# A change to a kernel

A Trainium2 kernel in raw Bass. Each change is traced through the code before it is run; then its result is given, and at the end why.

## The inputs

From the reference program:

~~~python
D_MODEL = 1024
BATCH = 1
SEQ = 1024
DEPTH = 2
DEC_BATCH = 8
DEC_SEQ = 1
PAST_LEN = 8192
PAGE_SIZE = 128
N_META = 16
CHUNK = 64
N_MIXERS = 2
N_GLA_LAYERS = (DEPTH + 1) // 2
N_SSD_LAYERS = DEPTH // 2
NORM_EPS = 1e-6
GLA_HEADS = 4
GLA_DK = D_MODEL // 2
GLA_DV = D_MODEL
GLA_HK = GLA_DK // GLA_HEADS
GLA_HV = GLA_DV // GLA_HEADS
GLA_RANK = 16
GLA_TAU = 16.0
GLA_IN = 2 * GLA_DK + 2 * GLA_DV + GLA_RANK
SSD_EXPAND = 2
SSD_DINNER = SSD_EXPAND * D_MODEL
SSD_HEADDIM = 64
SSD_HEADS = SSD_DINNER // SSD_HEADDIM
SSD_GROUPS = 4
SSD_HPG = SSD_HEADS // SSD_GROUPS
SSD_STATE = 128
SSD_CONV = 4
SSD_CONV_DIM = SSD_DINNER + 2 * SSD_GROUPS * SSD_STATE
SSD_IN = SSD_DINNER + SSD_CONV_DIM + SSD_HEADS
kernel_name = "hybrid_gla_ssd_meta_decoder_step"
_drawn_inputs = setup_inputs
def setup_inputs(seed: int = 0) -> dict:
    key = jax.random.key(seed)
    ks = jax.random.split(key, 24)
    f32 = jnp.float32
    nrm = lambda k, shape, s: jax.random.normal(k, shape, f32) * s
    dt0 = jnp.exp(jax.random.uniform(ks[17], (N_SSD_LAYERS, SSD_HEADS), f32,
                                     np.log(1e-3).astype(np.float32), np.log(1e-1).astype(np.float32)))
    return {
        "x_prompt": nrm(ks[0], (BATCH, SEQ, D_MODEL), 1.0),
        "x_sample": nrm(ks[1], (DEC_BATCH, DEC_SEQ, D_MODEL), 1.0),
        "state_gla": nrm(ks[2], (N_GLA_LAYERS, DEC_BATCH, GLA_HEADS, GLA_HK, GLA_HV), 0.1),
        "state_ssm": nrm(ks[3], (N_SSD_LAYERS, DEC_BATCH, SSD_HEADS, SSD_HEADDIM, SSD_STATE), 0.1),
        "state_conv": nrm(ks[4], (N_SSD_LAYERS, DEC_BATCH, SSD_CONV - 1, SSD_CONV_DIM), 1.0),
        "meta_tokens": nrm(ks[5], (N_META, D_MODEL), 1.0),
        "pre_norm": 1.0 + nrm(ks[6], (DEPTH, D_MODEL), 0.02),
        "post_norm": 1.0 + nrm(ks[7], (DEPTH, D_MODEL), 0.02),
        "gla_w_in": nrm(ks[8], (N_GLA_LAYERS, D_MODEL, GLA_IN), D_MODEL ** -0.5),
        "gla_w_gate_up": nrm(ks[9], (N_GLA_LAYERS, GLA_RANK, GLA_DK), GLA_RANK ** -0.5),
        "gla_b_gate": nrm(ks[10], (N_GLA_LAYERS, GLA_DK), 0.1),
        "gla_w_norm": 1.0 + nrm(ks[11], (N_GLA_LAYERS, GLA_DV), 0.02),
        "gla_w_out": nrm(ks[12], (N_GLA_LAYERS, GLA_DV, D_MODEL), GLA_DV ** -0.5),
        "ssd_w_in": nrm(ks[13], (N_SSD_LAYERS, D_MODEL, SSD_IN), D_MODEL ** -0.5),
        "ssd_conv_w": nrm(ks[14], (N_SSD_LAYERS, SSD_CONV, SSD_CONV_DIM), SSD_CONV ** -0.5),
        "ssd_conv_b": nrm(ks[15], (N_SSD_LAYERS, SSD_CONV_DIM), 0.02),
        "ssd_dt_bias": dt0 + jnp.log(-jnp.expm1(-dt0)),
        "ssd_a_log": jnp.log(jax.random.uniform(ks[18], (N_SSD_LAYERS, SSD_HEADS), f32, 1.0, 16.0)),
        "ssd_d_skip": 1.0 + nrm(ks[19], (N_SSD_LAYERS, SSD_HEADS), 0.1),
        "ssd_w_norm": 1.0 + nrm(ks[20], (N_SSD_LAYERS, SSD_DINNER), 0.02),
        "ssd_w_out": nrm(ks[21], (N_SSD_LAYERS, SSD_DINNER, D_MODEL), SSD_DINNER ** -0.5),
    }
def setup_inputs(seed=0):
    import zlib
    import numpy as np
    out = dict(_drawn_inputs(seed))
    spreads = {}
    factors = {}
    for name, (base, spread) in spreads.items():
        noise = np.random.default_rng([zlib.crc32(name.encode()), seed]).standard_normal(out[name].shape)
        drawn = base * np.exp(spread * noise) if base else spread * noise
        out[name] = __import__('jax').numpy.asarray(drawn.astype(out[name].dtype))
    for name, factor in factors.items():
        out[name] = (out[name] * factor).astype(out[name].dtype)
    return out
~~~

## The kernel

This version passes the check below. Parts that the changes do not touch are left out, as marked.

~~~python
from contextlib import ExitStack
from dataclasses import dataclass
import concourse.bass as bass
from concourse import mybir
F32 = mybir.dt.float32
F32R = mybir.dt.float32r
I32 = mybir.dt.int32
ALU = mybir.AluOpType
ACT = mybir.ActivationFunctionType
P = 128
D = 1024
KT = D // P
NS = 8
NM = 16
SEQ = 1024
C0 = NS + NM
T = C0 + SEQ
STEPS = 1 + SEQ // P
EPS = 1e-6
U = 4
# ... lines 21 to 24 left out
SH = 32
# ... lines 26 to 36 left out
GROUP_STEPS = [list(range(5)), list(range(5, STEPS))]
# ... lines 38 to 41 left out
UNITS = [(L, G, u) for L in range(2) for G in range(2) for u in range(U)]
EVENTS = [(u, s) for G in range(2) for u in range(U) for s in GROUP_STEPS[G]]
def step_cols(s):
    return (0, C0) if s == 0 else (C0 + P * (s - 1), P)
def group_of(s):
    return 0 if s < 5 else 1
def ev(u, s):
    return 5 * u + s if s < 5 else 5 * U + 4 * u + s - 5
# ... lines 50 to 70 left out
class Plan:
# ... lines 72 to 75 left out
        for L, G, u in UNITS:
# ... lines 77 to 85 left out
        self.at = (0, 0)
        self.fill_in(self.skeleton())
    def unit(self, L, G, u):
# ... lines 89 to 93 left out
        if u == 0:
            steps, b = GROUP_STEPS[G], len(pieces)
# ... lines 96 to 116 left out
        if L == 0:
# ... lines 118 to 120 left out
            for j in range(TILES[0]):
                tile(j, "gated" if j >= 4 else "plain")
                if u == 0 and j < U:
                    for g in groups:
                        pieces.append(Piece("head", L, G, u, j, g))
        else:
            for j in range(TILES[1]):
                tile(j, "conv" if j < 6 else "gated")
                if u == 0 and j == 2:
                    pieces.append(Piece("sizes", L, G, u, -1, 0))
                    if G == 0:
                        pieces.append(Piece("columns", L, G, u, -1, 0))
                if G == 1 and j >= 7:
                    pieces.append(Piece("tail", L, G, u, j - 7, 0))
    def before(self, i, tasks):
        self.early.setdefault(max(i, 0), []).extend(tasks)
    def skeleton(self):
        tasks = []
        def stage(L, name, e, first_only=False):
            if 0 <= e < len(EVENTS):
                u, s = EVENTS[e]
                if name.startswith("r_"):
                    if u == U - 1 and not (name == "r_in" and L == 1 and s in GROUP_STEPS[1]):
                        tasks.append((name, L, s))
                elif name == "load":
                    k = UNITS.index((L, group_of(s), u))
                    if s == GROUP_STEPS[group_of(s)][0]:
                        tasks.append(("mark", k))
                    tasks.append(("load", L, u, s))
                    if (L, u, s) == (1, U - 1, GROUP_STEPS[1][2]):
                        tasks.extend(("r_in", L, q) for q in GROUP_STEPS[1])
                else:
                    tasks.append((name, L, u, s))
        gla = [("distance", 1), ("keys", 0), ("levels", 0), ("decay", 1), ("turn", -1), ("fill", 0.5), ("load", 2),
               ("fill", 0.5), ("samples", 0.4), ("state", 0), ("fill", 0.5), ("attend", 0), ("scale", 1),
               ("products", -1), ("weight", 0, 0), ("values", 1), ("square", 0), ("r_add", -2), ("r_in", -1),
               ("fill", 0.5), ("lows",), ("fill", 0.5), ("weight", 1, 0), ("r_square", -1), ("r_out", -2),
               ("fill", 0.5), ("lows",)]
        ssd = [("decay_first", 1), ("samples", 0.8), ("decay_last", 1), ("scan", 0), ("fill", 0.5), ("lows",),
               ("weight", 3, 1), ("fill", 0.5), ("gates", 0), ("load", 2), ("lows",), ("fill", 0.3), ("norm", 0),
               ("inputs", 1), ("products_late", -1), ("weight", 0, 0), ("fill", 0.5), ("lows",), ("fill", 0.5),
               ("products_first", -1), ("turn", 0), ("square", 0), ("weight", 1, 0), ("r_add", -2), ("r_in", -1),
               ("fill", 0.3), ("lows",), ("weight", 2, 0), ("fill", 0.3), ("r_square", -1), ("r_out", -2), ("fill", 0.3)]
        start = [(0, ("load", 0)), (0, ("load", 1)), (0, ("values", 0)), (0, ("distance", 0)), (0, ("decay", 0)),
                 (0, ("scale", 0))]
        between = [(0, ("turn", 0)), ("fill", 0.5), (0, ("products", 0)), (1, ("load", 0)), (1, ("load", 1)),
                   (0, ("r_add", -1)), (0, ("r_out", -1)), (0, ("r_in", 0)), ("fill", 0.8), (0, ("r_square", 0)),
                   (1, ("decay", 0)), ("fill", 0.5), (1, ("inputs", 0)), ("fill", 0.8), (0, ("r_add", 0)),
                   (0, ("r_out", 0)), ("fill", 0.7)]
        end = [(1, ("products", 0)), (1, ("r_add", -1)), (1, ("r_out", -1)), (1, ("r_in", 0)), (1, ("r_square", 0)),
               (1, ("r_add", 0)), (1, ("r_out", 0))]
# ... lines 172 to 179 left out
        for L, steps in enumerate((gla, ssd)):
            for e, (u, s) in enumerate(EVENTS):
                G = group_of(s)
                group = GROUP_STEPS[G]
                share = 0.4 if s == 0 else 1.0
                for name, *at in steps:
                    if name == "fill":
                        tasks.append(("fill", at[0] * share))
                    elif name == "samples":
                        if s == 0:
                            if L == 1:
                                tasks.append(("meta", u))
# ... lines 192 to 212 left out
                if L == 1 and ((G, u, s) == (0, U - 1, 2) or (G == 1 and u < U - 1 and s == group[0])):
# ... lines 214 to 267 left out
        self.at = (i, p + 1) if p + 1 < piece.parts else (i + 1, 0)
# ... lines 269 to 281 left out
    def fill_in(self, tasks):
        marks = [i for i, t in enumerate(tasks) if t[0] == "mark"]
        assert [tasks[i][1] for i in marks] == list(range(len(UNITS)))
        for i, task in enumerate(tasks):
            if task[0] == "mark":
                self.pieces_to(self.goal(task[1]))
                if task[1] + 1 < len(UNITS):
                    end = marks[task[1] + 1]
                    room = sum(t[1] for t in tasks[i:end] if t[0] == "fill")
                    base = self.spent(self.at)
                    rate = (self.goal(task[1] + 1) - base) / room
                    filled = 0.0
                else:
                    rate = 0.0
            elif task[0] == "fill":
                if rate:
                    filled += task[1]
                    self.pieces_to(base + rate * filled)
            elif task[0] == "weight":
                self.high(("out", task[1]))
            elif task[0] == "lows":
                self.low_now()
            else:
                self.order.append(task)
def hybrid_kernel(nc, x_prompt, x_sample, state_gla, state_ssm, state_conv, meta_tokens, pre_norm,
                  post_norm, gla_w_in, gla_w_gate_up, gla_b_gate, gla_w_norm, gla_w_out, ssd_w_in,
                  ssd_conv_w, ssd_conv_b, ssd_dt_bias, ssd_a_log, ssd_d_skip, ssd_w_norm, ssd_w_out,
# ... lines 309 to 315 stand in the diff
             w_in=(gla_w_in[0], ssd_w_in[0]), w_out=(gla_w_out[0], ssd_w_out[0]), w_up=gla_w_gate_up[0],
             state_gla=state_gla, gla_prompt=gla_prompt, gla_sample=gla_sample, state_ssm=state_ssm,
             ssm_prompt=ssm_prompt, ssm_sample=ssm_sample, state_conv=state_conv, conv_prompt=conv_prompt,
             conv_sample=conv_sample, gla_w_norm=gla_w_norm, ssd_w_norm=ssd_w_norm, gla_b_gate=gla_b_gate,
             conv_w=ssd_conv_w, conv_b=ssd_conv_b, dt_bias=ssd_dt_bias, a_log=ssd_a_log, d_skip=ssd_d_skip)
    plan = Plan()
    with ExitStack() as top:
        def holder(stack, prefix):
            def sb(name, shape, dt=F32):
                return stack.enter_context(nc.sbuf_tensor(prefix + name, shape, dt))
            return sb
        sb = holder(top, "")
        m = {}
        with ExitStack() as ctx:
            m["last_rows"] = holder(ctx, "")("last_rows", [P, len(GROUP_STEPS[1]), D])
        m["h"] = sb("h", [P, 2, KT, GROUP_LEN[0]], F32R)
        m["y"] = sb("y_acc", [P, STEPS, D])
        m["w"] = sb("w", [P, 2, 2, KT, P], F32R)
        m["raw"] = sb("w_raw", [P, 2, D])
        m["ident"] = sb("ident", [P, P])
        m["tri"] = sb("tri", [P, P])
        m["tri0"] = sb("tri0", [C0, C0])
        m["ones"] = sb("ones", [P, P])
        m["power"] = sb("power", [P, 1])
# ... lines 340 to 346 stand in the diff
        m["pre"], m["cu"], m["th"] = sb("before_conv", [P, 2, 515]), sb("conv", [P, 2, 512]), sb("stage", [P, RING, 512])
        m["ctail"], m["cvp"], m["cvo"] = sb("conv_tail", [P, 24, 3]), sb("conv_cols", [P, 24, 11]), sb("conv_rows", [11, 2, 256])
        m["S"] = sb("states", [P, 1024])
        for name, shape in (("dt", [P, STEPS, SH]), ("ac", [P, STEPS, SH]), ("cols", [P, 16, 2, NS]),
                            ("dskip", [P, SH]), ("sc", [P, 24, 3, NS]), ("bias", [SH, 1]), ("alog", [SH, 1]),
                            ("aexp", [SH, 1]), ("sample_sizes", [SH, 2, NS])):
            m[name] = sb("t_" + name, shape)
        m["banks"] = [top.enter_context(nc.psum_tensor(f"bank{i}", [P, 512], F32)) for i in range(8)]
        with ExitStack() as ctx:
            g = Gla.memory(holder(ctx, "g_"))
        with ExitStack() as ctx:
            s = Ssd.memory(holder(ctx, "s_"))
        m["wo"] = (g["wo"], s["wo"])
        sem = nc.alloc_semaphore
        with nc.cleanup_on_exit():
            W = Weights(m, d, sem, plan)
            rows = Rows(m, d, sem, plan)
# ... lines 364 to 369 left out
            W.piece_done, W.handed = pieces.done, gla.handed
            rows.added_to, rows.old_turned = (gla.added, ssd.added), pieces.old_turned
            rows.h_free = pieces.all_done
# ... lines 373 to 375 left out
def program(block, plan, W, rows, gates, sizes, consts, pieces, layers):
# ... lines 377 to 379 left out
    def _(sp):
        first = [task for task in order if task[0] == "n_in"][:len(GROUP_STEPS[0])]
        for task in first:
            rows.load_norm(sp, task[1], task[2])
        W.load(sp, 0)
        W.load(sp, 1)
        consts.load(sp)
        gates.load(sp)
        sizes.load(sp)
        for task in order:
            name, *at = task
            if name == "wload":
                if at[0] < len(plan.weights):
                    W.load(sp, *at)
            elif name == "store":
                pieces.store(sp, *at)
            elif name == "load":
                layers[at[0]].load(sp, *at[1:])
# ... lines 398 to 405 stand in the diff
            elif name == "park":
                ssd.park(sp, *at)
            elif name == "unpark":
                ssd.unpark(sp, *at)
        gla.all_saved(sp)
        pieces.all_stored(sp)
        rows.all_stored(sp)
        sizes.all_moved(sp)
    @block.gpsimd
    def _(pool):
        consts.prepare(pool)
        rows.prepare(pool)
        for task in order:
            name, *at = task
            if name == "piece" and at == [10, 0]:
                gla.prepare(pool)
                gla.first_samples(pool)
            elif name == "sample":
                layers[at[0]].pool_sample(pool, *at[1:])
            elif name == "n_square":
# ... lines 426 to 431 stand in the diff
                ssd.pool_keep(pool, *at)
            elif name == "decay" and at == [1, 0, 0]:
                ssd.prepare(pool)
                ssd.first_samples(pool)
        gla.samples_out(pool)
        ssd.samples_out(pool)
    @block.scalar
    def _(act):
        for task in order:
            name, *at = task
            if name == "high":
                W.high(act, *at)
            elif name == "evac":
                pieces.act_evac(act, *at)
            elif name == "finish":
                pieces.act_finish(act, *at)
            elif name == "store":
# ... lines 449 to 472 left out
    def _(dve):
        gla.clear(dve)
        for task in order:
# ... lines 476 to 486 left out
            elif name == "r_add":
                rows.add(dve, *at)
# ... lines 489 to 510 left out
            elif name == "meta":
# ... lines 512 to 517 left out
    def _(pe):
        consts.wait_made(pe)
        for task in order:
# ... lines 521 to 539 left out
            elif name == "meta":
# ... lines 541 to 549 left out
class Constants:
    def __init__(self, m, d, sem):
        self.m = m
        self.rows = m["S"][0:24, :].rearrange("p (i c) -> p i c", i=8)
# ... lines 554 to 556 left out
        self.parts = [(src.rearrange("(a p) -> a p", p=P), n) for src, n in parts]
    def load(self, sp):
        for i, (src, n) in enumerate(self.parts):
            sp.dma_start(self.rows[0:n, i, :], src).then_inc(self.loaded, 16)
    def prepare(self, pool):
# ... lines 562 to 565 left out
        pool.affine_select(out=ident[:, :], in_=ident[:, :], compare_op=ALU.not_equal, fill=1.0,
                           base=0, pattern=[[-1, P]], channel_multiplier=1).then_inc(made, 1)
        pool.affine_select(out=tri[:, :], in_=tri[:, :], compare_op=ALU.is_ge, fill=0.0,
                           base=0, pattern=[[1, P]], channel_multiplier=-1).then_inc(made, 1)
# ... lines 570 to 575 left out
    def pe_turn(self, pe, bank):
        pe.wait_ge(self.loaded, 16 * len(self.parts))
        for i, (_, n) in enumerate(self.parts):
# ... lines 579 to 588 left out
class Weights:
# ... lines 590 to 599 left out
        L, G, u, j = self.plan.tiles[w]
# ... lines 601 to 612 left out
    def load(self, sp, i):
# ... lines 614 to 616 left out
        if kind == "in":
            L, G, u, j = self.plan.tiles[w]
            src = self.d["w_in"][L].rearrange("(k p) f -> p k f", p=P)
            if j == TILES[L]:
                n, c = (GR, GLA_COLS["g"]) if L == 0 else (SH, SSD_COLS["dt"])
                sp.dma_start(self.raw(i)[:, :, 0:n], src[:, :, c:c + n]).then_inc(self.raw_in[i % 2], 16)
                sp.dma_start(self.raw(i)[:, :, n:P], src[:, :, n:P]).then_inc(self.raw_in[i % 2], 16)
            else:
                c = self.column(w)
                sp.dma_start(self.raw(i), src[:, :, c:c + P]).then_inc(self.raw_in[i % 2], 16)
# ... lines 627 to 635 left out
    def out_products(self, pe, L, u, s, half, yt, bank):
        G, wo, tiles, n = group_of(s), self.m["wo"][L], WOUT[L], step_cols(s)[1]
        for k in range(tiles):
            if half == 0 and s == GROUP_STEPS[G][0]:
# ... lines 640 to 645 left out
        L, G, u, k = w
        t = u * WOUT[L] + k + (16 if L == 0 else 0)
        return self.m["wn"][:, t:t + 1]
    def high(self, act, i):
# ... lines 650 to 655 left out
        else:
            L, G, u, k = w
            if (G, u) != (0, 0):
                act.wait_ge(self.out_done[L], 2 * ev(u, GROUP_STEPS[G][0]))
# ... lines 660 to 668 left out
        else:
            dve.scalar_tensor_tensor(out=self.part(i, 1), in0=self.raw(i), scalar=self.norm_column(w), in1=hi,
                                     op0=ALU.mult, op1=ALU.subtract).then_inc(self.w_lo, 1)
class Rows:
    RUNS = {("n", 0, 0): 0, ("n", 0, 1): 0, ("r", 0, 0): 1, ("n", 1, 0): 2, ("r", 0, 1): 3, ("n", 1, 1): 4,
            ("r", 1, 0): 5, ("r", 1, 1): 5}
    def __init__(self, m, d, sem, plan):
        self.m, self.d = m, d
        self.jobs = {}
        for task in plan.order:
            if task[0] in ("n_square", "r_square"):
                self.jobs[(task[0][0], *task[1:])] = len(self.jobs)
        self.squares, n = {}, 0
        for task in plan.order:
            if task[0] in ("n_square", "r_square"):
                n += 2
                self.squares[(task[0][0], *task[1:])] = n
            elif task[0] == "square":
# ... lines 687 to 702 stand in the diff
                  5: (self.n_scaled, 18)}
        if run:
            sp.wait_ge(*scaled[run])
        src = self.d["pre" if kind == "n" else "post"][L:L + 1, :]
        sp.dma_start(self.m["pw"][:, :], src.to_broadcast([P, D])).then_inc(self.pw_in, 16)
    def load_norm(self, sp, L, s):
# ... lines 709 to 717 stand in the diff
            copies = [(0, d["xp"][0, P * (s - 1):P * s, :])]
        if L == 0 and G == 1 and first:
            self.old_turned(sp)
        for p0, src in copies:
            sp.dma_start(self.m["y"][p0:p0 + src.shape[0], s, :], src).then_inc(self.n_in[s % 5], 16)
# ... lines 723 to 764 stand in the diff
        pool.wait_ge(self.ready, 2)
    def square(self, act, job):
        kind, L, s = job
        n, m, j = step_cols(s)[1], self.m, self.jobs[job]
        if kind == "n":
            act.wait_ge(self.n_in[s % 5], self.arrived(L, s))
        for half in range(2):
            if kind == "r":
                act.wait_ge(self.added_to[L], 2 * ev(U - 1, s) + half + 1)
            before = self.squares[job] - 2 + half
            if before:
                act.wait_ge(self.squared, before)
            act.activation(m["junk"][0:n, :], m["y"][0:n, s, 512 * half:512 * half + 512], ACT.Square,
                           accum_out=m["stats"][0:n, half, j:j + 1]).then_inc(self.squared, 1)
    def root(self, pool, job):
        n, st, j = step_cols(job[2])[1], self.m["stats"], self.jobs[job]
        pool.wait_ge(self.squared, self.squares[job])
        pool.tensor_tensor(st[0:n, 2, j:j + 1], st[0:n, 0, j:j + 1], st[0:n, 1, j:j + 1],
                           ALU.add).then_inc(self.meant, 1)
        pool.wait_ge(self.meant, 2 * j + 1)
        pool.tensor_scalar(st[0:n, 2, j:j + 1], st[0:n, 2, j:j + 1], 1.0 / D, EPS, ALU.mult,
                           ALU.add).then_inc(self.meant, 1)
        pool.wait_ge(self.meant, 2 * j + 2)
        pool.tensor_tensor(st[0:n, 3, j:j + 1], st[0:n, 2, j:j + 1], self.m["power"][0:n, :],
                           ALU.pow).then_inc(self.rooted, 1)
    def rstd(self, job):
        j = self.jobs[job]
        return self.m["stats"][0:step_cols(job[2])[1], 3, j:j + 1]
    def scale(self, dve, L, s):
        n, job, row = step_cols(s)[1], ("n", L, s), self.m["y"][:, s, :]
        dve.wait_ge(self.pw_in, 16 * (self.RUNS[("n", L, group_of(s))] + 1))
        dve.wait_ge(self.rooted, self.jobs[job] + 1)
        dve.scalar_tensor_tensor(out=row[0:n, :], in0=row[0:n, :], scalar=self.rstd(job), in1=self.m["pw"][0:n, :],
                                 op0=ALU.mult, op1=ALU.mult).then_inc(self.n_scaled, 1)
    def add(self, dve, L, s):
        n, job, row, j = step_cols(s)[1], ("r", L, s), self.m["y"][:, s, :], L * STEPS + s
        dve.wait_ge(self.pw_in, 16 * (self.RUNS[("r", L, group_of(s))] + 1))
# ... lines 802 to 813 stand in the diff
        for a in range(4):
            f = (4 * half + a) * P
            last = pe.transpose(bank[:, a * n:a * n + n], self.m["y"][0:n, s, f:f + P], self.m["ident"][0:n, 0:n])
        return last
    def columns(self, s, half, part):
        c, n = step_cols(s)
        c -= GROUP_COL[group_of(s)]
        return self.m["h"][:, part, 4 * half:4 * half + 4, c:c + n]
class Gates:
    def __init__(self, m, d, sem, up):
        self.m, self.d, self.up = m, d, up
        (self.up_in, self.absd, self.exped, self.logged, self.summed, self.scanned) = (
            sem("gate_" + x) for x in ("up_in", "absd", "exped", "logged", "summed", "scanned"))
        self.stored = [sem(f"gate_stored{i}") for i in range(2)]
    def room(self, G):
        q, n = GROUP_STEPS[G], GROUP_LEN[G]
        room = self.m["y"][:, q[0]:q[-1] + 1, :].rearrange("p s d -> p (s d)")
# ... lines 831 to 837 left out
    def count(self, G, u, g):
        return 2 * u + g + 1 if G == 0 else 2 * U + u + 1
# ... lines 840 to 847 left out
    def act_head(self, act, G, u, g, bank):
        if u >= 2:
            act.wait_ge(self.scanned, U * G + u - 1)
# ... lines 851 to 853 left out
    def dve_head(self, dve, G, u, g, bank):
# ... lines 855 to 858 left out
        return dve.tensor_scalar(t2[:, self.span(G, g)], bank[:, 0:CGS[g][1]], self.m["bg"][:, u:u + 1], 0.0,
                                 ALU.add, ALU.min)
    def act_log(self, act, G, u):
# ... lines 862 to 864 left out
        act.wait_ge(self.exped, U * G + u + 1)
        act.activation(t1, t1, ACT.Ln, bias=1.0).then_inc(self.logged, 1)
    def dve_sum(self, dve, G, u):
        t1, t2 = (x[u % 2] for x in self.room(G)[0:2])
        i = U * G + u + 1
# ... lines 870 to 874 left out
        for s in GROUP_STEPS[G]:
            a, n = step_cols(s)
            a -= GROUP_COL[G]
            a, n = (NS, NM) if s == 0 else (a, n)
            last = dve.tensor_tensor_scan(t2[:, a:a + n], self.m["ones"][:, 0:n], t1[:, a:a + n], 0.0, ALU.mult,
                                          ALU.add)
        last.then_inc(self.scanned, 1)
    def store(self, sp, G, u):
        sp.wait_ge(self.scanned, U * G + u + 1)
        c, n = GROUP_COL[G], GROUP_LEN[G]
        sp.dma_start(self.d["gq"][u, 2 * P:3 * P, c:c + n], self.room(G)[1][u % 2]).then_inc(self.stored[u % 2], 16)
class Sizes:
    def __init__(self, m, d, sem):
# ... lines 888 to 892 left out
        q = m["y"][:, GROUP_STEPS[1][0]:STEPS, :].rearrange("p s d -> p (s d)")
        self.old = q[0:3 * NS, 0:CONV]
    def room(self, G):
        q, n = GROUP_STEPS[G], GROUP_LEN[G]
        room = self.m["y"][:, q[0]:q[-1] + 1, :].rearrange("p s d -> p (s d)")
        return [room[0:SH, i * n:(i + 1) * n] for i in range(3)]
    def load(self, sp):
# ... lines 900 to 904 left out
        sp.dma_start(m["dskip"][:, :], d["d_skip"].to_broadcast([P, SH])).then_inc(self.small_in, 16)
# ... lines 906 to 920 left out
    def act_low(self, act, G, g, bank):
        if (G, g) == (0, 0):
            act.wait_ge(self.small_in, 48)
        act.activation(self.room(G)[0][:, self.span(G, g)], bank[0:SH, 0:CGS[g][1]], ACT.Abs,
                       bias=self.m["bias"][:, :]).then_inc(self.absd, 1)
    def dve_low(self, dve, G, g, bank):
        dve.wait_ge(self.absd, g + 1)
        return dve.tensor_scalar(self.room(G)[1][:, self.span(G, g)], bank[0:SH, 0:CGS[g][1]], self.m["bias"][:, :],
                                 0.0, ALU.add, ALU.max)
# ... lines 930 to 937 left out
    def dve_sum(self, dve, G):
        t1, t2, ac = self.room(G)
        dve.wait_ge(self.logged, G + 1)
        dve.tensor_tensor(t2, t2, t1, ALU.add).then_inc(self.dt_done, 1)
# ... lines 942 to 947 left out
        for s in GROUP_STEPS[G]:
            a, n = step_cols(s)
            a -= GROUP_COL[G]
            a, n = (NS, NM) if s == 0 else (a, n)
            last = dve.tensor_tensor_scan(ac[:, a:a + n], self.m["ones"][0:SH, 0:n], t1[:, a:a + n], 0.0, ALU.mult,
                                          ALU.add)
        last.then_inc(self.scanned, 1)
    def act_samples(self, act, G):
        act.wait_ge(self.scanned, G + 1)
        if G == 0:
            both = self.m["sample_sizes"]
            act.activation(both[:, 0, :], self.room(G)[2][:, 0:NS], ACT.Exp).then_inc(self.ea_done, 1)
            act.activation(both[:, 1, :], self.room(G)[1][:, 0:NS], ACT.Copy).then_inc(self.ea_done, 1)
    def store(self, sp, G):
        sp.wait_ge(self.scanned, G + 1)
        c, n = GROUP_COL[G], GROUP_LEN[G]
        sp.dma_start(self.d["acd"][:, c:c + n], self.room(G)[2]).then_inc(self.stored, 16)
    def pe_turn(self, pe, G, bank):
# ... lines 966 to 969 left out
        q = GROUP_STEPS[G]
        for i, s in enumerate(q):
            c, n = step_cols(s)
            c -= GROUP_COL[G]
            pe.transpose(bank[0:n, i * SH:(i + 1) * SH], t2[:, c:c + n], ident[0:SH, 0:SH])
            last = pe.transpose(bank[0:n, 160 + i * SH:160 + (i + 1) * SH], ac[:, c:c + n], ident[0:SH, 0:SH])
        return last
    def pe_columns(self, pe, bank):
        pe.wait_ge(self.ea_done, 2)
        both = self.m["sample_sizes"][:, :, :].rearrange("p i b -> p (i b)")
        for h in range(SH):
            a, rows = h // 2, slice(HD * (h % 2), HD * (h % 2) + HD)
            last = pe.matmul(bank[rows, 2 * NS * a:2 * NS * (a + 1)],
                             self.m["ident"][0:SH, h:h + 1].to_broadcast([SH, HD]), both, start=True, stop=True)
# ... lines 984 to 986 left out
    def act_keep(self, act, G, bank):
        q = GROUP_STEPS[G]
        rows = ((slice(0, 1), C0), (slice(1, len(q)), P)) if G == 0 else ((slice(0, len(q)), P),)
        for steps, n in rows:
            for name, at in (("dt", 0), ("ac", 160)):
                view = bank[0:n, at:at + 160].rearrange("p (s h) -> p s h", h=SH)[:, steps, :]
# ... lines 993 to 995 left out
class Pieces:
    def __init__(self, m, d, sem, plan, W, rows, gates, sizes, consts):
        self.m, self.d, self.plan, self.W, self.rows, self.gates, self.sizes = m, d, plan, W, rows, gates, sizes
# ... lines 999 to 1001 left out
        self.done, self.tanhed, self.convolved, self.silued, self.packed, self.n_high = (
            sem("piece_" + x) for x in ("done", "tanhed", "convolved", "silued", "packed", "n_high"))
# ... lines 1004 to 1040 left out
    def wait_free(self, engine, i):
        engine.wait_ge(self.free[i % 3], i // 3 + 1)
    def wait_slot(self, engine, i):
        q = self.stage[i]
        if q >= RING:
            engine.wait_ge(self.stored[q % RING], 16 * (q // RING))
    def wait_finished(self, engine, i):
        if self.list[i].kind == "conv":
            engine.wait_ge(self.silued, self.conv[i] + 1)
        else:
            self.wait_free(engine, i)
# ... lines 1052 to 1055 left out
    def all_done(self, engine):
        engine.wait_ge(self.done, len(self.list))
    def all_free(self, engine):
        for i in range(len(self.list) - 3, len(self.list)):
            self.wait_free(engine, i)
    def old_turned(self, engine):
        for i in self.olds:
            self.wait_free(engine, i)
# ... lines 1064 to 1067 left out
    def pe_piece(self, pe, i, part):
# ... lines 1069 to 1101 left out
        last.then_inc(self.done, 1)
# ... lines 1103 to 1115 left out
    def act_evac(self, act, i):
        p, bank, m = self.list[i], self.bank(i), self.m
        n = CGS[p.g][1]
        act.wait_ge(self.done, i + 1)
# ... lines 1120 to 1162 left out
    def dve_drain(self, dve, i):
# ... lines 1164 to 1174 left out
        elif p.kind == "gated":
            dve.wait_ge(self.tanhed, self.tanhs[i])
            self.wait_slot(dve, i)
            dve.scalar_tensor_tensor(out=self.slot(i)[:, 0:n], in0=self.work(i)[:, 0:n], scalar=1.0, in1=bank[:, 0:n],
                                     op0=ALU.add, op1=ALU.mult).then_inc(self.free[i % 3], 1)
        elif p.kind == "conv":
# ... lines 1181 to 1187 left out
            def tap(k):
                return dve.scalar_tensor_tensor(out=u[:, off:n], in0=x[:, k:k + w], scalar=cw[:, k, a:a + 1],
                                                in1=u[:, off:n], op0=ALU.mult, op1=ALU.add)
# ... lines 1191 to 1197 left out
            if p.g == 0:
                self.mark(dve.tensor_tensor(u[:, 0:NS], u[:, 0:NS], m["sc"][:, a, 0, :], ALU.add))
# ... lines 1200 to 1224 left out
        elif p.kind in ("head", "low") and p.g == GROUP_CGS[p.G][-1]:
# ... lines 1226 to 1232 left out
    def old_products(self, dve, i):
# ... lines 1234 to 1240 left out
        for k in (1, 2):
            dve.wait_ge(self.chain, last)
            last = self.mark(dve.tensor_tensor(sc[:, :, 0, :], sc[:, :, 0, :], sc[:, :, k, :], ALU.add))
    def consts_kept(self, engine):
        for i, p in enumerate(self.list):
            if p.kind == "consts":
                self.wait_free(engine, i)
    def dve_finish(self, dve, i):
        p = self.list[i]
        n = CGS[p.g][1]
        if p.kind == "conv":
            dve.wait_ge(self.tanhed, self.tanhs[i])
            dve.scalar_tensor_tensor(out=self.slot(i)[:, 0:n], in0=self.slot(i)[:, 0:n], scalar=1.0,
                                     in1=self.work(i)[:, 0:n], op0=ALU.add, op1=ALU.mult).then_inc(self.silued, 1)
    def store(self, sp, i):
# ... lines 1256 to 1269 left out
        elif i in self.stage:
            self.wait_finished(sp, i)
            c, n = CGS[p.g]
            if p.L == 0:
                row = (0, 1, 3, 4, 5, 6)[p.j]
                dst = d["gq"][p.u, row * P:(row + 1) * P, c:c + n]
            else:
                dst = d["sq"][p.u, p.j * P:(p.j + 1) * P, c:c + n]
            sp.dma_start(dst, self.slot(i)[:, 0:n]).then_inc(self.stored[self.stage[i] % RING], 16)
# ... lines 1279 to 1281 left out
class Gla:
    @staticmethod
    def memory(sb):
        return dict(
            wo=sb("w_out", [P, 2, 2, D], F32R), up=sb("gate_up", [GR, U * HK]), mask=sb("lmask", [P, 7, P]),
# ... lines 1287 to 1295 left out
    def __init__(self, m, d, sem, mem, W, gates, pieces):
        self.m, self.d, self.W, self.gates, self.pieces, self.rows = m, d, W, gates, pieces, pieces.rows
        self.t = mem
        self.TA, self.TB, L0, L1, self.O = m["banks"][3:8]
        self.L = (L0, L1)
        self.S = m["S"][:, :].rearrange("p (u v) -> p u v", u=U)
# ... lines 1302 to 1315 left out
    def handed(self, engine):
        engine.wait_ge(self.added, 2 * len(EVENTS))
        self.samples_out(engine)
    def load(self, sp, u, s):
        e, (c, n) = ev(u, s), step_cols(s)
        G = group_of(s)
        if s == GROUP_STEPS[G][0]:
# ... lines 1323 to 1329 left out
        sp.dma_start(self.tokens(u, s), self.d["gq"][u, :, c:c + n].rearrange("(t p) c -> p t c", p=P)).then_inc(
            self.ck_in[e % 2], 16)
    def store_state(self, sp, u, s):
        if s == STEPS - 1:
            sp.wait_ge(self.s_new, ev(u, s) + 1)
            sp.dma_start(self.d["gla_prompt"][0, 0, u], self.S[:, u, :]).then_inc(self.s_saved, 16)
    def all_saved(self, sp):
        sp.wait_ge(self.s_saved, 16 * U)
    def prepare(self, pool):
# ... lines 1339 to 1354 left out
        for v, h, off in views:
            pool.affine_select(out=v, in_=v, compare_op=ALU.is_ge, fill=0.0, base=-off,
                               pattern=[[-2 * h, v.shape[1]], [0, h]],
# ... lines 1358 to 1360 left out
        for v, h, off in views:
            pool.affine_select(out=v, in_=v, compare_op=ALU.is_ge, fill=0.0, base=off + h - 1,
                               pattern=[[2 * h, v.shape[1]], [0, h]],
                               channel_multiplier=-1).then_inc(consts, 1)
        n += len(views)
        pool.affine_select(out=rowsel[:, NS:NS + 1], in_=rowsel[:, NS:NS + 1], compare_op=ALU.is_ge,
                           fill=0.0, base=-NS, pattern=[[0, 1]], channel_multiplier=1).then_inc(consts, 1)
        n += 1
        pool.wait_ge(consts, n)
        pool.tensor_tensor(mask[:, 0, :], mask[:, 0, :], mask[:, 1, :], ALU.add).then_inc(consts, 1)
        assert n + 1 == self.CONSTS
    def states(self, out, i):
        u, b = divmod(i, 4)
# ... lines 1374 to 1382 left out
    def pool_sample(self, pool, u, i):
# ... lines 1384 to 1386 left out
        if i + SAMPLES - 1 < 4 * U:
            self.load_sample(pool, i + SAMPLES - 1)
    def samples_out(self, pool):
        for i in range(SAMPLES):
            pool.wait_ge(self.ss_out[i], 16 * ((4 * U + SAMPLES - 1 - i) // SAMPLES))
    def root(self, pool, u, s):
# ... lines 1393 to 1397 left out
        pool.tensor_scalar(t["omean"][0:n, q], t["osum"][0:n, q], 1.0 / HV, EPS, ALU.mult,
                           ALU.add).then_inc(self.meant, 1)
# ... lines 1400 to 1402 left out
    def dve_distance(self, dve, u, s):
# ... lines 1404 to 1416 left out
        for li, h in enumerate(sizes):
            v = b.rearrange("p (b w) -> p b w", w=2 * h)
            dve.tensor_tensor(E[:, li, off:n].rearrange("p (b w) -> p b w", w=2 * h), v,
                              v[:, :, h - 1:h].to_broadcast([P, v.shape[1], 2 * h]), ALU.subtract)
# ... lines 1421 to 1504 left out
        x, E, L = self.tokens(u, s), t["E"][:, e % 2, :, :], self.L
# ... lines 1506 to 1524 left out
    def dve_levels(self, dve, u, s):
# ... lines 1526 to 1530 left out
        part = sum(len(gla_masks(q)) for _, q in EVENTS[:e])
# ... lines 1532 to 1569 left out
    def dve_sample(self, dve, u, i):
# ... lines 1571 to 1573 left out
        for b in range(2):
            c = 2 * (i % 4) + b
            dve.scalar_tensor_tensor(out=t["ss"][:, i % SAMPLES, b, :], in0=t["ss"][:, i % SAMPLES, b, :],
                                     scalar=t["eb"][:, e % 2, c:c + 1], in1=self.L[i % 2][:, b * HV:(b + 1) * HV],
                                     op0=ALU.mult, op1=ALU.add).then_inc(self.ss_new, 1)
    def pe_state(self, pe, u, s):
# ... lines 1580 to 1583 left out
        else:
            self.output_free(pe, e)
            pe.wait_ge(self.k_turned, sum(1 for _, q in EVENTS[:e + 1] if q))
# ... lines 1587 to 1589 left out
    def dve_state(self, dve, u, s):
# ... lines 1591 to 1595 left out
        else:
            dve.scalar_tensor_tensor(out=S, in0=S, scalar=t["eb"][:, e % 2, n - 1:n], in1=self.TB[:, P:P + HV],
                                     op0=ALU.mult, op1=ALU.add).then_inc(self.s_new, 1)
# ... lines 1599 to 1615 left out
        before = self.rows.squares[("square", 0, u, s)] - 1
# ... lines 1617 to 1651 left out
    def act_products(self, act, u, s):
        t, e, n = self.t, ev(u, s), step_cols(s)[1]
        if s in (0, 5):
            for i in range(2):
                act.wait_ge(self.gates.stored[i], 16 * 2 * (group_of(s) + 1))
# ... lines 1657 to 1678 left out
def add_products(dve, y, bank, rstd):
    return dve.scalar_tensor_tensor(out=y, in0=bank, scalar=rstd, in1=y, op0=ALU.mult, op1=ALU.add)
class Ssd:
    @staticmethod
    def memory(sb):
        return dict(
            wo=sb("w_out", [P, 4, 2, D], F32R), ck=sb("chunk", [P, 2, 6, P]), zc=sb("z", [P, 2, 4, P]),
            acb=sb("decay", [P, 2, HPG, P]), el=sb("e_last", [P, 2, HPG]), wl=sb("w_last", [P, 2, HPG]),
            ea=sb("e_sum", [P, 2, HPG]), bt=sb("b_turned", [P, P]), cbm=sb("cb", [P, P]), xdt=sb("xdt", [P, 512]),
            xw=sb("xw", [P, 512]), y=sb("ys", [P, 512]), ythi=sb("yt_hi", [P, 4, P], F32R),
# ... lines 1689 to 1692 left out
        self.m, self.d, self.W, self.sizes, self.pieces, self.rows, self.gla = m, d, W, sizes, pieces, pieces.rows, gla
# ... lines 1694 to 1722 left out
    def load(self, sp, u, s):
        t, d, e, (c, n) = self.t, self.d, ev(u, s), step_cols(s)
        G = group_of(s)
        if s == GROUP_STEPS[G][0]:
# ... lines 1727 to 1735 left out
        sp.dma_start(self.tokens(u, s), d["sq"][u, 0:6 * P, c:c + n].rearrange("(t p) c -> p t c", p=P)).then_inc(
            self.ck_in[e % 2], 16)
        sp.dma_start(self.decay(u, s), d["acd"][HPG * u:HPG * u + HPG, c:c + n].unsqueeze(0).to_broadcast(
# ... lines 1739 to 1741 left out
        sp.dma_start(t["zc"][:, e % 2, :, 0:n], d["sq"][u, 6 * P:10 * P, c:c + n].rearrange(
# ... lines 1743 to 1752 left out
    def prepare(self, pool):
        self.gla.handed(pool)
        row = self.t["meta_row"]
        pool.memset(row[:, :], 1.0).then_inc(self.consts, 1)
        pool.memset(self.t["yc"][:, :, :], 0.0).then_inc(self.consts, 1)
        pool.wait_ge(self.consts, 2)
        pool.affine_select(out=row[:, :], in_=row[:, :], compare_op=ALU.is_ge, fill=0.0, base=-NS,
# ... lines 1760 to 1762 left out
    def load_sample(self, pool, i):
        u, b = divmod(i, NS)
# ... lines 1765 to 1771 left out
    def pool_sample(self, pool, u, b):
# ... lines 1773 to 1776 left out
        if i + SAMPLES - 1 < NS * U:
            self.load_sample(pool, i + SAMPLES - 1)
    def samples_out(self, pool):
        for i in range(SAMPLES):
            pool.wait_ge(self.ss_out[i], 16 * ((NS * U + SAMPLES - 1 - i) // SAMPLES))
        pool.wait_ge(self.s_saved, 16 * U)
    def root(self, pool, u, s):
# ... lines 1784 to 1788 left out
        pool.tensor_scalar(t["ymean"][0:n, q], t["ysum"][0:n, q], 1.0 / 512, 4 * EPS, ALU.mult,
                           ALU.add).then_inc(self.meant, 1)
# ... lines 1791 to 1799 left out
        L, ac = self.decay(u, s), self.m["ac"]
# ... lines 1801 to 1845 left out
        L, x = self.decay(u, s), self.tokens(u, s)
# ... lines 1847 to 1873 left out
    def spread_four(self, pe, u, b0, bank_b, bank_c):
        x = self.tokens(u, 0)
        for row, bank in ((4, bank_b), (5, bank_c)):
            for i in range(4):
                last = pe.matmul(bank[:, i * P:(i + 1) * P], x[:, row, b0 + i:b0 + i + 1].to_broadcast([P, P]),
# ... lines 1879 to 1898 left out
    def dve_sample(self, dve, u, b):
# ... lines 1900 to 1905 left out
        for j in range(4):
            last = dve.scalar_tensor_tensor(out=st[:, j, :], in0=B, scalar=xdc[:, j, b:b + 1], in1=st[:, j, :],
                                            op0=ALU.mult, op1=ALU.add)
        last.then_inc(self.ss_new, 1)
    def dve_answer(self, dve, u, b):
# ... lines 1911 to 1919 left out
        for j in range(4):
            last = dve.tensor_tensor_reduce(out=y[:, j * P:(j + 1) * P], in0=st[:, j, :], in1=C, scale=1.0, scalar=0.0,
                                            op0=ALU.mult, op1=ALU.add, accum_out=self.t["yc"][:, j, b:b + 1])
# ... lines 1923 to 1939 left out
    def dve_meta(self, dve, u):
# ... lines 1941 to 1944 left out
        elif u == 0:
            dve.wait_ge(self.gla.s_saved, 16 * U)
        dve.tensor_copy(self.S[:, u % 2, :], self.SU[:, :]).then_inc(self.s_new, 1)
    def pe_scan(self, pe, u, s):
        t, e, n = self.t, ev(u, s), step_cols(s)[1]
        x, G = self.tokens(u, s), self.decay(u, s)
        if s:
            self.banks_free(pe, e)
            if s == GROUP_STEPS[1][0]:
# ... lines 1954 to 1961 left out
        if s == GROUP_STEPS[1][0] and u:
# ... lines 1963 to 1967 left out
    def dve_scan(self, dve, u, s):
# ... lines 1969 to 1982 left out
        if s:
# ... lines 1984 to 1987 left out
            dve.tensor_tensor(S, S, self.SU[:, :], ALU.add).then_inc(self.s_new, 1)
# ... lines 1989 to 1995 left out
        own = dve.tensor_tensor(y[0:n, :], y[0:n, :], self.Y[0][0:n, :], ALU.add)
        if s:
            self.link(dve, own)
            dve.wait_ge(self.chain, from_state)
            dve.tensor_tensor(y[0:n, :], y[0:n, :], xw[0:n, :], ALU.add).then_inc(self.y_summed, 1)
        else:
            self.mark(own)
    def last_unit(self, u, s):
        return (group_of(s), u) == (1, U - 1)
# ... lines 2005 to 2024 left out
    def dve_gate(self, dve, u, s):
        e, n, y = ev(u, s), step_cols(s)[1], self.t["y"]
        if s == 0:
            dve.wait_ge(self.inter, e + 1)
            dve.wait_ge(self.chain, self.links)
            dve.tensor_tensor(y[0:n, :], y[0:n, :], self.Y[1][0:n, :], ALU.add).then_inc(self.y_summed, 1)
# ... lines 2031 to 2038 left out
        before = self.rows.squares[("square", 1, u, s)] - 1
# ... lines 2040 to 2073 left out
    def act_products(self, act, u, s):
        t, e, n = self.t, ev(u, s), step_cols(s)[1]
        if s in (0, 5):
            act.wait_ge(self.sizes.stored, 16 * (group_of(s) + 1))
# ... lines 2078 to 2093 left out
    def kept(self, u):
        return self.X if u == U - 1 else self.Y[0]
    def pe_keep(self, pe, u):
        e = ev(u, STEPS - 1)
        pe.wait_ge(self.s_new, e + 1)
        pe.wait_ge(self.skipped, e + 1)
        if u < U - 1:
# ... lines 2101 to 2106 left out
    def act_keep(self, act, u):
        act.wait_ge(self.s_turned, u + 1)
        for i in range(SAMPLES):
            act.wait_ge(self.ss_out[i], 16 * ((NS * U + SAMPLES - 1 - i) // SAMPLES))
# ... lines 2111 to 2115 left out
_OUTS = [(1, SEQ, D), (NS, 1, D), (1, 1, U, HK, HV), (1, 1, SH, HD, P), (1, 1, 3, CONV),
         (1, NS, U, HK, HV), (1, NS, SH, HD, P), (1, NS, 3, CONV)]
def kernel(**inputs):
# ... lines 2119 to 2124 left out
    for name in _INS:
        a = _np.ascontiguousarray(inputs[name])
        arrays[f"in_{name}_dram"] = a
        args.append(nc.dram_tensor(f"in_{name}_dram", a.shape, _mybir.dt.from_np(a.dtype), kind="ExternalInput").ap())
    for i, shape in enumerate(_OUTS):
        args.append(nc.dram_tensor(f"out_{i}_dram", shape, _mybir.dt.float32, kind="ExternalOutput").ap())
# ... lines 2131 to 2133 left out
~~~

## The check

Each version is built for the chip and then run in the instruction-level simulator with its race detector on. The run must end, and the outputs must be finite and agree with the reference within bounds. A version can fail by a data race, a semaphore race, a deadlock, NaN or inf, wrong values, a read of memory that it has not written, or a refusal by the build. The simulator fills memory that was never written with NaN and refuses most reads of bytes that still belong to an earlier tile. The race detector takes semaphore waits and drains, with what follows from them, as order. Queue order serves between TensorE's matmuls and transposes, except in the row-tile case below; on another engine it does not order a compute instruction's write after an earlier compute instruction's read, whatever the distance. It also counts as data races, when nothing orders them, two engines on one PSUM bank and 32-partition quadrant, reads included; two matmuls from different row tiles of one tiling mode into one bank and quadrant; and two Pool instructions in which different Q7 cores both read or both write the same 16 partitions, the cores being counted from each operand's start partition. A wait on an engine's compute instruction covers its earlier compute instructions. Most reads of SBUF or PSUM bytes last written under another tensor's name are refused, padding included.

## Change 1, to the kernel above

~~~diff
--- before.py
+++ after.py
@@ -309,7 +309,7 @@
                   y_prompt, y_sample, gla_prompt, ssm_prompt, conv_prompt, gla_sample, ssm_sample,
                   conv_sample):
     d = {}
-    for name, shape in (("gq", [U, 7 * P, T]), ("sq", [U, 10 * P, T]), ("acd", [SH, T]), ("x1", [T, D]),
+    for name, shape in (("gq", [U, 7 * P, T]), ("sq", [U, 10 * P, T]), ("acd", [SH, T]), ("meta_rows", [NM, D]),
                         ("parked", [U, P, 512])):
         d[name] = nc.dram_tensor(f"kept_{name}", shape, F32, kind="Internal").ap()
     d.update(xp=x_prompt, xs=x_sample, meta=meta_tokens, pre=pre_norm, post=post_norm, yp=y_prompt, ys=y_sample,
@@ -340,7 +340,6 @@
         m["wn"] = sb("wn", [P, 24])
         m["bg"] = sb("bg", [P, U])
         m["cw"] = sb("cw", [P, 5, 24])
-        m["rows"] = sb("x_rows", [P, 2, D])
         m["pw"] = sb("norm_weight", [P, D])
         m["junk"] = sb("squares", [P, 512])
         m["stats"] = sb("stats", [P, 4, 4 * STEPS])
@@ -398,8 +397,8 @@
             elif name == "n_in" and task not in first:
                 rows.load_norm(sp, *at)
             elif name == "r_in":
-                rows.load_residual(sp, *at)
-            elif name == "r_out":
+                rows.residual(sp, *at)
+            elif name == "r_out" and rows.added_here(*at):
                 rows.store(sp, *at)
             elif name == "turn" and at[0] == 0:
                 gla.store_state(sp, *at[1:])
@@ -426,6 +425,8 @@
                 rows.root(pool, ("n", *at))
             elif name == "r_square":
                 rows.root(pool, ("r", *at))
+            elif name == "r_out" and not rows.added_here(*at):
+                rows.accumulate(pool, *at)
             elif name == "square":
                 layers[at[0]].root(pool, *at[1:])
             elif name == "keep":
@@ -687,16 +688,24 @@
                 n += 1
                 self.squares[task] = n
         self.n_in = [sem(f"n_in{i}") for i in range(5)]
-        self.r_in = [sem(f"r_in{i}") for i in range(2)]
+        self.r_in, self.last_out, self.base = sem("r_in"), sem("r_last_out"), [sem(f"r_base{i}") for i in range(2)]
         self.x1_out = [sem(f"x1_out{i}") for i in range(2)]
         self.y_out = [sem(f"y_out{i}") for i in range(2)]
         (self.ready, self.pw_in, self.squared, self.meant, self.rooted, self.n_scaled, self.r_scaled,
          self.r_added) = (sem("row_" + x) for x in ("ready", "pw_in", "squared", "meant", "rooted",
                                                     "n_scaled", "r_scaled", "r_added"))
-    def place(self, j):
-        if j < 2 * STEPS - len(GROUP_STEPS[1]):
-            return self.m["rows"][:, j % 2, :]
-        return self.m["last_rows"][:, j - 2 * STEPS + len(GROUP_STEPS[1]), :]
+    def added_here(self, L, s):
+        return (L, group_of(s)) == (1, 1)
+    def place(self, s):
+        return self.m["last_rows"][:, s - GROUP_STEPS[1][0], :]
+    def stream(self, L, s):
+        d = self.d
+        if s:
+            return [(0, d["yp"][0, P * (s - 1):P * s, :])]
+        return [(0, d["ys"][:, 0, :]), (NS, d["meta_rows"])][0:2 - L]
+    def wait_layer(self, engine, L, s):
+        done, row0 = (self.x1_out, 1) if L == 0 else (self.y_out, 0)
+        engine.wait_ge(done[s % 2], 16 * (s // 2 + 1 + (row0 if s % 2 == 0 else 0)))
     def weight_run(self, sp, kind, L, G):
         run = self.RUNS[(kind, L, G)]
         scaled = {1: (self.n_scaled, 9), 2: (self.r_scaled, 5), 3: (self.n_scaled, 14), 4: (self.r_scaled, 9),
@@ -709,9 +718,8 @@
         d, G, (c, n) = self.d, group_of(s), step_cols(s)
         first = s == GROUP_STEPS[G][0]
         if L == 1:
-            sp.wait_ge(self.r_added, s + 1)
-            sp.wait_ge(self.x1_out[s % 2], 16 * (s // 2 + 1))
-            copies = [(0, d["x1"][c:c + n, :])]
+            self.wait_layer(sp, 0, s)
+            copies = self.stream(0, s)
         elif s == 0:
             copies = [(0, d["xs"][:, 0, :]), (NS, d["meta"])]
         else:
@@ -723,42 +731,47 @@
         if first and (L, G) != (0, 1):
             self.weight_run(sp, "n", L, G)
     def arrived(self, L, s):
-        both = 2 if s % 5 < 4 else 1
+        both = (2 if s % 5 < 4 else 1) + (1 if s % 5 == 0 else 0)
         return 16 * (both * L + (2 if s >= 5 else 1) + (1 if s % 5 == 0 else 0))
-    def load_residual(self, sp, L, s):
-        d, (c, n) = self.d, step_cols(s)
-        j = L * STEPS + s
+    def residual(self, sp, L, s):
         if s == 0 or (L, s) == (0, 5):
             self.weight_run(sp, "r", L, group_of(s))
-        if (L, group_of(s)) == (1, 1):
-            self.h_free(sp)
-        elif j >= 2:
-            pL, ps = divmod(j - 2, STEPS)
-            out = (self.x1_out if pL == 0 else self.y_out)[ps % 2]
-            sp.wait_ge(out, 16 * (ps // 2 + 1))
-        if L == 1:
-            copies = [(0, d["x1"][c:c + n, :])]
-        elif s == 0:
-            copies = [(0, d["xs"][:, 0, :]), (NS, d["meta"])]
+        if L == 0:
+            self.first_rows(sp, s)
+        elif self.added_here(L, s):
+            self.load_residual(sp, L, s)
+    def first_rows(self, sp, s):
+        d = self.d
+        if s >= 2:
+            self.wait_base(sp, s - 2)
+        copies = [d["xp"][0, P * (s - 1):P * s, :]] if s else [d["xs"][:, 0, :], d["meta"]]
+        for (_, dst), src in zip(self.stream(0, s), copies):
+            sp.dma_start(dst, src).then_inc(self.base[s % 2], 16)
+    def wait_base(self, engine, s):
+        engine.wait_ge(self.base[s % 2], 16 * (s // 2 + 1 + (1 if s % 2 == 0 else 0)))
+    def load_residual(self, sp, L, s):
+        self.h_free(sp)
+        self.wait_layer(sp, 0, s)
+        sp.dma_start(self.place(s), self.stream(L, s)[0][1]).then_inc(self.r_in, 16)
+    def accumulate(self, pool, L, s):
+        pool.wait_ge(self.r_scaled, L * STEPS + s + 1)
+        if L == 0:
+            self.wait_base(pool, s)
         else:
-            copies = [(0, d["xp"][0, P * (s - 1):P * s, :])]
-        for p0, src in copies:
-            sp.dma_start(self.place(j)[p0:p0 + src.shape[0], :], src).then_inc(self.r_in[j % 2], 16)
+            self.wait_layer(pool, 0, s)
+        if s >= 2:
+            self.wait_layer(pool, L, s - 2)
+        for p0, dst in self.stream(L, s):
+            pool.dma_start(dst, self.m["y"][p0:p0 + dst.shape[0], s, :], accum_op=ALU.add).then_inc(
+                (self.x1_out if L == 0 else self.y_out)[s % 2], 16)
     def store(self, sp, L, s):
-        d, (c, n) = self.d, step_cols(s)
-        j = L * STEPS + s
-        sp.wait_ge(self.r_added, j + 1)
-        if L == 0:
-            dst, out = d["x1"][c:c + n, :], self.x1_out
-        elif s == 0:
-            n, dst, out = NS, d["ys"][:, 0, :], self.y_out
-        else:
-            dst, out = d["yp"][0, P * (s - 1):P * s, :], self.y_out
-        sp.dma_start(dst, self.place(j)[0:n, :]).then_inc(out[s % 2], 16)
+        sp.wait_ge(self.r_added, s - GROUP_STEPS[1][0] + 1)
+        sp.dma_start(self.stream(L, s)[0][1], self.place(s)).then_inc(self.last_out, 16)
     def all_stored(self, sp):
         for i in range(2):
-            sp.wait_ge(self.x1_out[i], 16 * ((STEPS + 1 - i) // 2))
-            sp.wait_ge(self.y_out[i], 16 * ((STEPS + 1 - i) // 2))
+            self.wait_layer(sp, 0, STEPS - 1 - i)
+            self.wait_layer(sp, 1, GROUP_STEPS[0][-1] - i)
+        sp.wait_ge(self.last_out, 16 * len(GROUP_STEPS[1]))
     def prepare(self, pool):
         pool.memset(self.m["power"][:, :], -0.5).then_inc(self.ready, 1)
         pool.memset(self.m["ones"][:, :], 1.0).then_inc(self.ready, 1)
@@ -802,12 +815,11 @@
         dve.wait_ge(self.rooted, self.jobs[job] + 1)
         dve.scalar_tensor_tensor(out=row[0:n, :], in0=row[0:n, :], scalar=self.rstd(job), in1=self.m["pw"][0:n, :],
                                  op0=ALU.mult, op1=ALU.mult).then_inc(self.r_scaled, 1)
-        dve.wait_ge(self.r_scaled, j + 1)
-        dve.wait_ge(self.r_in[j % 2], self.residual_in(j))
-        x = self.place(j)[0:n, :]
-        dve.tensor_tensor(x, x, row[0:n, :], ALU.add).then_inc(self.r_added, 1)
-    def residual_in(self, j):
-        return 16 * (j // 2 + 1 + (1 if j % 2 == 0 else 0))
+        if self.added_here(L, s):
+            dve.wait_ge(self.r_scaled, j + 1)
+            dve.wait_ge(self.r_in, 16 * (s - GROUP_STEPS[1][0] + 1))
+            x = self.place(s)
+            dve.tensor_tensor(x, x, row, ALU.add).then_inc(self.r_added, 1)
     def pe_turn(self, pe, L, s, half, bank):
         n = step_cols(s)[1]
         pe.wait_ge(self.n_scaled, L * STEPS + s + 1)
~~~

### Trace

1. Hunks in order.
 - DRAM scratch `x1` becomes `meta_rows [16, 1024]`.
 - `x_rows` (8 KiB per partition) leaves SBUF.
 - SP calls `residual`, and stores only where `added_here`.
 - Pool gains `accumulate` at `r_out`.
 - Semaphores: `r_in` becomes one; `last_out` and `base[2]` are new. `place`, `stream` and `wait_layer` are new or changed.
 - `load_norm` for L=1 reads `stream(0, s)`, and `arrived` changes.
 - `first_rows`, `wait_base`, `load_residual`, `accumulate`, `store` and `all_stored` are new or rewritten.
 - DVE `add` touches `last_rows` only for L=1, steps 5 to 8.

2. Base rows. `first_rows` copies xp to yp, or xs and meta to `ys` and `meta_rows`. s=0 puts 32 on `base[0]` and s=1 puts 16 on `base[1]`. s=2 first waits `base[0]>=32`, then brings it to 48. s=8 brings it to 96, and the formula gives 16*(4+1+1)=96. Odd s=7 gives 64. Can two steps' increments mix? No: `self.wait_base(sp, s - 2)` separates them, and the pair at s=0 is awaited as a pair.

3. `accumulate`, L=0. Pool waits `r_scaled >= s+1`, `base` for s, and `x1_out` for s-2. It then adds `y[p0:p0+n, s, :]` into DRAM. For s=0 there are two DMAs, partitions 0..7 and 8..23, giving 32. s=2 gives 48 and s=8 gives 96, which matches `wait_layer` with `row0=1`. The Trainium skill's DMA page ties accumulation during DMA to GpSimd, and also warns that an accumulate loses writes landing between its read and its write. The base write is awaited, and the later writers of those rows, in layer 1, come behind a wait on `x1_out`, so that hazard closes. The dtype is fp32 on both sides, so there is no cast.

4. `accumulate`, L=1, steps 0 to 4. `stream(1, 0)` is cut by `[0:2 - L]` to one entry, the 8 sample rows. `y_out[0]` goes 16, 32, 48 for s=0, 2, 4, and `y_out[1]` goes 16, 32 for s=1, 3. The formula with `row0=0` agrees. The `x1_out` wait on Pool covers the layer 0 addition. The earlier read by `load_norm` is ordered through n_in, the square, the root, `n_scaled` and the products behind `r_scaled`.

5. Does anything overwrite `y[:, s]` while the new DMA reads it? The next writer is `load_norm` for L=1. It dropped `r_added` but kept `self.wait_layer(sp, 0, s)`, which is completion of exactly that accumulate. The size rooms over steps 0..4 are written after the norm pieces of those steps in layer 1, hence after all five loads. The L=1 accumulates read steps 0..4 while group 1 uses rows 5..8 in `Sizes.room(1)`. The ranges are disjoint.

6. `arrived`. On `n_in[0]`, L=0 s=0 sends two (32), s=5 one (48), L=1 s=0 two (80), s=5 one (96). The formula gives 16*2=32, 16*3=48, 16*(3+2)=80 and 16*(3+3)=96. On `n_in[1]` the values are 16, 32, 48, 64 with both=2. On `n_in[4]` both=1 gives 16 and then 32. Could L=1 s=5 mix with L=1 s=0? `weight_run` at (0,5) has SP wait `n_scaled>=14`, which follows all five group 0 squares, and L=1 s=5 needs the result of that residual.

7. Last residuals. SP runs `h_free`, waits for the layer 0 sum of s, and loads `last_rows[s-5]`. The bytes shared with `h` are free after the last piece, and the DMA writes them under the name `last_rows` before DVE reads. Four DMAs increment the single `r_in`, while DVE waits 16, 32, 48 and 64 in turn. Is this a semaphore race? The Trainium skill warns that two DMAs in flight on one semaphore can fill each other's count. No instruction between the four issues waits on `r_in`; the `x1_out` waits may already be met. On silicon this would be a weakness if DVE could reach its first `r_in` wait while they are still in flight. In the old code, j=14 and j=16 were also issued together on `r_in[0]` with waits for 144 and 160, and `h_free` did not separate them. That overlap of one queue's increments got through this check, so either the detector evidently orders completions or increments of such equal loads on one queue, or something else in the kernel shows DVE that they have landed. The new form has the same kind of overlap, four deep. The suspicion remains as a residue but not as a finding.

8. `store`. The `r_added` counts are now 1..4 for s=5..8, increased only in the `added_here` branch. The DVE add waits `r_scaled>=j+1` and `r_in` first. The store overwrites yp rows whose read by `load_residual` was awaited. `last_out` is awaited at 64, the full total.

9. Deadlock. Pool meets `r_out` at the place in `order` where SP formerly stored.
 - `r_scaled` comes from the earlier `r_add`, and `base` from the earlier `r_in`.
 - SP's `n_in` for L=1 formerly needed its own store, so `r_out` must precede it in the order.
 - Pool's `ssd.prepare` at decay [1, 0, 0] blocks on `gla.added` 72. The last layer 0 products precede it in `between`. The r_out of s=7 is before it and that of s=8 after it; nothing in `handed` needs the latter.
 - SP's residual call for (1,0) still loads the norm weight after `n_scaled>=18`.
 The waits all point backward along `order`.

10. Removed SP waits. The `r_added` waits at stores and the `out` waits in residual loads only guarded `x_rows`, which is gone. The `pw` reuse has its own waits on `n_scaled` and `r_scaled`, with counts 5 and 9 unchanged, since `r_scaled` still rises once per step in `add`.

11. End of run. `all_stored` waits `x1_out` 96 and 64, `y_out` 48 and 32, and `last_out` 64, all equal to the totals. `meta_rows` is written by its base copy before any read. Whether an omitted line still names `m["rows"]` cannot be seen; no printed line does.

12. Values. Layer 0 computes x plus the scaled row, as before; layer 1 adds onto that sum in the same place. Each destination row is named once per DMA, so there is no lost addition.

13. Weighing. Every count resolves, and the accumulating DMAs are fenced on both sides. The riskiest new access is Pool's read-modify-write of `yp` while `y` is due for reuse. It is closed by `self.wait_layer(sp, 0, s)` in `load_norm` and `self.wait_base(pool, s)`. The shared `r_in` is the one remaining doubt, a possible semaphore race. The forecast is a pass.

Verdict before the run: it passes the check (chance of passing: 80 in 100).

### Result

The version passed the check. It also gave the right result on a Trainium2 chip.

## Why change 1 passed

A near version failed with a semaphore race:

~~~text
SemaphoreRace: SP (I-481) waits for semaphore $112 x1_out0 >= 32, which can be met by Pool (I-1725) (incremented it to 16), Pool (I-1726) (incremented it to 32) and also by Pool (I-1754) (incremented it to 48), Pool (I-1776) (incremented it to 64): on hardware the wait may pass after either.
~~~

From that version to this one (the hunks that bear on the fault; 5 others are left out):

~~~diff
--- before.py
+++ after.py
@@ -748,7 +757,9 @@
         pool.wait_ge(self.r_scaled, L * STEPS + s + 1)
         if L == 0:
-            pool.wait_ge(self.base[s % 2], 16 * (s // 2 + 1 + (1 if s % 2 == 0 else 0)))
+            self.wait_base(pool, s)
         else:
             self.wait_layer(pool, 0, s)
+        if s >= 2:
+            self.wait_layer(pool, L, s - 2)
         for p0, dst in self.stream(L, s):
             pool.dma_start(dst, self.m["y"][p0:p0 + dst.shape[0], s, :], accum_op=ALU.add).then_inc(
~~~

The place most easily broken is the pair `x1_out`. Steps 0, 2, 4, 6 and 8 of layer 0 all raise `x1_out[0]` from Pool DMAs, while SP in `load_norm` waits for step 0's total of 32. A DMA runs on up to 16 SDMA engines that finish independently, each adding its own part of the count. The DMA skill page says that two DMAs in flight on one semaphore can fill each other's count.

The line that holds is `self.wait_layer(pool, L, s - 2)` in `accumulate`. Pool issues step 2 only after `x1_out[0] >= 32`, which only step 0's two DMAs can supply. Step 4 likewise waits for 48, so each total has one meaning. Steps 3, 5 and 7 each wait in the same way for the step two before on `x1_out[1]`, and layer 1 does it on `y_out`.

The near version lacked that line. Its message names SP waiting for `x1_out0 >= 32`, met by I-1725 and I-1726 and also by I-1754 and I-1776. The last two are likely steps 2 and 4. The rule comes from the message and agrees with the skill page. Before the change, the wait on `out` for `j - 2` in the old `load_residual` preceded the add and store of `j`. That kept the `x1_out` increments apart.

The base copies have the matching guard `self.wait_base(sp, s - 2)`; its removal alone was not run.

The trace in hindsight. The forecast was right. Step 3 names the deciding wait for s-2 but does not say that it keeps one step's increments out of another's count; step 2 gives that argument for `base` only.

Step 10 is false: the removed `out` waits "only guarded `x_rows`". They also separated successive increments of one `x1_out` semaphore, two steps apart.

Step 7's "the detector evidently orders completions or increments" is a guess about the checker. The pass settles that the checker accepts the four loads on `r_in`. One right chip run does not remove the skill page's warning there. Step 11 leaves leftover uses of `m["rows"]` to omitted lines; the build and run settle that.

To carry over. When a change replaces stores with DMAs from another issuer, or drops a staging buffer, check whether the removed buffer waits also kept successive DMA increments of one semaphore apart, and find the new wait that does so before the next increment is issued.
